# Two-layer transformer trunk: dilated and causal attention, convolutional gated feed-forward

A Trainium2 kernel in Tile, and a series of changes to it. Each change is traced through the code, then its result is given.

The kernel runs two transformer layers over 256 tokens, the first with dilated and the second with causal attention, each followed by an output projection and a feed-forward block with a three-tap convolution and a Silu gate. `Stream` loads weight units by DMA and splits each into a `hi` part on ScalarE and a `lo` part on VectorE or GpSimd, and `mm3` sums three TensorE products per 128-row block in PSUM. The work is cut into turns: `turn` emits the tables `first`, `pre` and `post` around one block of matmuls, `mid` is emitted inside the block, and `at` queues each attention step for a later turn. Tiles of one name share `bufs` slots, and Tile derives the semaphores and slot releases from the written order, which `tc.manual_schedule()` keeps on each engine.

## The inputs

The reference program's inputs, by name, type and shape:

~~~text
x: float32 [1, 256, 1024]
attn_norm: float32 [2, 1024]
a_w_qkv: float32 [1, 1024, 9216]
a_q_norm: float32 [1, 3, 64]
a_k_norm: float32 [1, 3, 64]
a_w_o: float32 [1, 1024, 1024]
b_w_qkv: float32 [1, 1024, 3072]
b_q_norm: float32 [1, 64]
b_k_norm: float32 [1, 64]
b_w_o: float32 [1, 1024, 1024]
ffn_norm: float32 [2, 1024]
ffn_w_up: float32 [2, 1024, 5632]
ffn_conv_w: float32 [2, 3, 5632]
ffn_conv_b: float32 [2, 5632]
ffn_w_down: float32 [2, 2816, 1024]
~~~

## The kernel

This version passes the check below.

~~~python
from contextlib import ExitStack
import numpy as np
import concourse.bass as bass
import concourse.tile as tile
from concourse import mybir
from concourse.masks import make_identity
from concourse._compat import with_exitstack
F32 = mybir.dt.float32
F32R = mybir.dt.float32r
I32 = mybir.dt.int32
AF = mybir.ActivationFunctionType
ALU = mybir.AluOpType
AX = mybir.AxisListType
P = 128
D = 1024
S = 256
NH = 16
HD = 64
NG = 3
DFF = 2816
NFB = DFF // P
PK = 8 + 128 + 128 + 2 * 8 * NFB
EPS = 1e-6
HS = 4
SW = HS * HD
NSEC = NH // HS
NEG = -1.0e30
PAIRS = ((128, 1), (512, 4), (2048, 16))
RAW, WB, QB, TB, AHEAD = 4, 8, 5, 6, 5
WARM = 4
SPARE = {152 + 3 * i + 2 for i in range(6)}
OUT_UNITS = ((0, 0), (0, 1), (1, 0), (1, 1), (0, 2), (1, 2), (0, 3), (1, 3))
OUT_ORDER = (((1, 0, 0, 1), (1, 1, 0, 1), (2, 0, 2, 3), (0, 1, 2), (1, 0, 4, 5), (0, 0, 6), (0, 0, 7), (0, 1, 3), (1, 1, 4),
              (1, 1, 5), (0, 1, 6), (0, 1, 7)),
             tuple((1, 0, u) for u in range(8)) + tuple((int(u < 6), 1, u) for u in range(8)))
def r32(ap):
    return ap.bitcast(F32)
class Stream:
    def __init__(self, nc, pool, srcs, spare):
        self.nc, self.pool, self.srcs, self.spare = nc, pool, srcs, spare
        self.raw, self.parts = [], []
        self.taken = self.free = self.done = 0
        self.gone = set()
    def load(self, n=RAW):
        while len(self.raw) < min(len(self.srcs), self.done + n):
            src = self.srcs[len(self.raw)]
            t = self.pool.tile(list(src.shape), F32, name="raw", bufs=RAW)
            if len(src.shape) > 3 and src.shape[2] > 1:
                for i in range(src.shape[1]):
                    self.nc.sync.dma_start(t[:, i], src[:, i])
            else:
                self.nc.sync.dma_start(t, src)
            self.raw.append(t)
    def start(self, n=1):
        for _ in range(n):
            if len(self.parts) < min(len(self.srcs), self.free + WB):
                raw = self.raw[len(self.parts)]
                hi = self.pool.tile(list(raw.shape), F32R, name="whi", bufs=WB)
                lo = self.pool.tile(list(raw.shape), F32R, name="wlo", bufs=WB)
                self.nc.scalar.activation(hi, raw, AF.Copy)
                self.parts.append((hi, lo))
    def finish(self, n=WB):
        while self.done < len(self.parts) and n > 0:
            n -= 1
            hi, lo = self.parts[self.done]
            e = self.nc.gpsimd if self.done in self.spare else self.nc.vector
            e.tensor_sub(lo, self.raw[self.done], r32(hi))
            self.done += 1
            self.load()
    def pump(self, n=1):
        self.start(n)
        self.finish()
    def take(self, n):
        while len(self.parts) < self.taken + n:
            k = len(self.parts)
            self.pump()
            assert len(self.parts) > k
        self.taken += n
        return [(i, *self.parts[i]) for i in range(self.taken - n, self.taken)]
    def release(self, *units):
        self.gone.update(u[0] for u in units)
        while self.free in self.gone:
            self.free += 1
@with_exitstack
def trunk_kernel(ctx, tc, x, a_w_qkv, a_w_o, b_w_qkv, b_w_o, ffn_norm, ffn_w_up, ffn_w_down, gains, pack, mask_a, mask_b,
                 out):
    nc = tc.nc
    cp = ctx.enter_context(tc.tile_pool(name="cp", bufs=1))
    wp = ctx.enter_context(tc.tile_pool(name="wp", bufs=1))
    bp = ctx.enter_context(tc.tile_pool(name="bp", bufs=1))
    sp = ctx.enter_context(tc.tile_pool(name="sp", bufs=1))
    ps = ctx.enter_context(tc.tile_pool(name="ps", bufs=1, space=bass.MemoryType.PSUM))
    ctx.enter_context(tc.manual_schedule())
    def qkv_cols(w, k0, nk, c0, n, stride):
        row = w.shape[1]
        return bass.AP(tensor=w.tensor, offset=w.offset + k0 * P * row + c0,
                       ap=[[row, P], [P * row, nk], [stride, n], [1, SW]])
    def qkv_units(w, ng):
        h3 = ng * NH * HD
        for sec in range(NSEC):
            for g in range(ng):
                c0 = g * NH * HD + sec * SW
                yield from (qkv_cols(w, 2 * u, 2, c0, 2, h3) for u in range(4))
            c0 = 2 * h3 + sec * SW
            if ng == 3:
                yield from (qkv_cols(w, 2 * u, 2, c0, 2, NH * HD) for u in range(4))
                c0 += 2 * NH * HD
            yield from (qkv_cols(w, 4 * u, 4, c0, 1, SW) for u in range(2))
    def out_units(w):
        wv = w.rearrange("(k p) n -> p k n", p=P)
        for n, u in OUT_UNITS:
            yield wv[:, 2 * u:2 * u + 2, n * 512:(n + 1) * 512]
    NPAIR = NFB // 2
    NT = 3
    DOWNS = {f: (2 * f - 4, 2 * f - 3) for f in range(2, NPAIR - NT + 2)}
    def ffn_units(l):
        wu = ffn_w_up[l].rearrange("(k p) n -> p k n", p=P)
        wd = ffn_w_down[l].rearrange("(b p) n -> p b n", p=P)
        for f in range(NPAIR):
            for j in range(2):
                c0 = j * DFF + f * 2 * P
                yield from (wu[:, 4 * h:4 * h + 4, c0:c0 + 2 * P] for h in range(2))
            yield from (wd[:, b, :] for b in DOWNS.get(f, ()))
        for b in range(NFB - 2 * NT, NFB):
            yield wd[:, b, :]
    ws = Stream(nc, wp, [u for l, (q, ng, o) in enumerate(((a_w_qkv[0], NG, a_w_o[0]), (b_w_qkv[0], 1, b_w_o[0])))
                         for it in (qkv_units(q, ng), out_units(o), ffn_units(l)) for u in it], SPARE)
    now = [0]
    first, pre, mid, post = {}, {}, {}, {}
    def at(table, dt, fn, *args):
        table.setdefault(now[0] + dt, []).append((fn, args))
    def turn(fn, pump=2):
        t = now[0]
        ws.start(min(pump, 1 if len(ws.parts) - ws.taken >= AHEAD else 2))
        for f, a in first.pop(t, ()):
            f(*a)
        ws.finish(1)
        for f, a in pre.pop(t, ()):
            f(*a)
        ws.finish()
        if fn is not None:
            fn()
        for f, a in post.pop(t, ()):
            f(*a)
        now[0] += 1
    xr = cp.tile([P, 2, D], F32, name="xr")
    def gain_row(l):
        g = cp.tile([P, D], F32, name="gain", bufs=1)
        nc.gpsimd.dma_start(g, ffn_norm[l:l + 1, :].to_broadcast([P, D]))
        return g
    def load_classes(c, h):
        cols = slice(h * 512, (h + 1) * 512)
        for a in range(2):
            nc.sync.dma_start(xr[a * 64:(a + 1) * 64, c, cols],
                              x[0].rearrange("(i a c) d -> a c i d", a=2, c=2)[a, c, :, cols])
    gn = cp.tile([P, 2, 8], F32, name="gn")
    load_classes(0, 0)
    nc.gpsimd.dma_start(gn, gains.rearrange("p (l k) -> p l k", l=2))
    ident = cp.tile([P, P], F32, name="ident")
    make_identity(nc, ident)
    ws.load(2)
    load_classes(0, 1)
    ws.load(4)
    for h in range(2):
        load_classes(1, h)
    pk = cp.tile([P, PK], F32, name="pk")
    nc.gpsimd.dma_start(pk, pack)
    mA = cp.tile([P, 768], F32, name="mA")
    nc.gpsimd.dma_start(mA, mask_a)
    mB = cp.tile([P, 384], F32, name="mB")
    nc.gpsimd.dma_start(mB, mask_b)
    gcol = pk[:, 0:8].rearrange("p (j g) -> p j g", j=2)
    tabs = [pk[:, 8 + 64 * l:72 + 64 * l].rearrange("p (c j d) -> p c j d", c=2, j=2) for l in range(2)]
    gbf = pk[:, 136:264].rearrange("p (m d) -> p m d", d=16)
    cwT = [pk[:, 264 + l * 176:440 + l * 176] for l in range(2)]
    CG = cp.tile([P, 2, 4, 2, 16], F32, name="CG")
    SG = cp.tile([P, 2, 4, 2, 16], F32, name="SG")
    for tab, m0, m1 in ((tabs[0], 0, 6), (tabs[1], 6, 8)):
        for c in range(2):
            n = m1 - m0
            g = gbf[:, m0:m1]
            o = CG[:, c].rearrange("p g j d -> p (g j) d")[:, m0:m1]
            nc.gpsimd.tensor_mul(o, tab[:, c, 0:1, :].to_broadcast([P, n, 16]), g)
            o = SG[:, c].rearrange("p g j d -> p (g j) d")[:, m0:m1]
            nc.gpsimd.tensor_mul(o[:, :, 0:8], tab[:, c, 1:2, 0:8].to_broadcast([P, n, 8]), g[:, :, 8:16])
            nc.gpsimd.tensor_mul(o[:, :, 8:16], tab[:, c, 1:2, 8:16].to_broadcast([P, n, 8]), g[:, :, 0:8])
    gqk = cp.tile([P, 4], F32, name="gqk")
    nc.gpsimd.tensor_mul(gqk, gcol[:, 0, :], gcol[:, 1, :])
    nc.gpsimd.memset(gqk[0:16, :], 1.0)
    nc.gpsimd.memset(gqk[64:80, :], 1.0)
    MAGIC = 1597463007.0
    def rsqrt_pool(ssq, scale, keep=None):
        e = nc.gpsimd
        n = ssq.shape[-1]
        def new(name, dt=F32):
            return sp.tile([P, 2 * HS], dt, name=name, bufs=2)[:, 0:n]
        v = new("rs_v")
        e.tensor_scalar(v, ssq, scale, EPS, op0=ALU.mult, op1=ALU.add)
        yi = new("rs_y", I32)
        e.tensor_scalar(yi, v.bitcast(I32), -0.5, MAGIC, op0=ALU.mult, op1=ALU.add)
        y = yi.bitcast(F32)
        for cubic in (True, False):
            t, s = new("rs_t"), new("rs_s")
            y2 = new("rs_y2") if cubic or keep is None else keep
            e.tensor_mul(t, y, y)
            e.tensor_mul(t, t, v)
            if cubic:
                e.tensor_scalar(s, t, 0.375, -1.25, op0=ALU.mult, op1=ALU.add)
                e.tensor_mul(s, s, t)
                e.tensor_scalar(s, s, 1.875, None, op0=ALU.add)
            else:
                e.tensor_scalar(s, t, -0.5, 1.5, op0=ALU.mult, op1=ALU.add)
            e.tensor_mul(y2, s, y)
            y = y2
        return y
    def rsqrt_rows(acc, scale):
        w = sp.tile([P, 4], F32, name="rn_v", bufs=2)
        nc.vector.tensor_scalar(w[:, 0:1], acc[:, 0:1], 64 * scale, 64 * EPS, op0=ALU.mult, op1=ALU.add)
        nc.vector.scalar_tensor_tensor(w[:, 1:2], acc[:, 1:2], 64 * scale, w[:, 0:1], op0=ALU.mult, op1=ALU.add)
        yi = sp.tile([P, 1], I32, name="rn_i", bufs=2)
        nc.vector.tensor_scalar(yi, w[:, 1:2].bitcast(I32), -0.5, MAGIC - 2.0 ** 31, op0=ALU.mult, op1=ALU.add)
        nc.vector.tensor_scalar_mul(w[:, 2:3], w[:, 1:2], 0.25)
        nc.vector.tensor_scalar_mul(w[:, 3:4], w[:, 1:2], 0.0625)
        y = yi.bitcast(F32)
        for i in range(3):
            t = sp.tile([P, 1], F32, name="rn_t", bufs=2)
            nc.vector.scalar_tensor_tensor(t, y, w[:, i + 1:i + 2], y, op0=ALU.mult, op1=ALU.mult)
            y2 = sp.tile([P, 1], F32, name="rn_y" if i < 2 else "rn_r", bufs=2 if i < 2 else 4)
            nc.vector.scalar_tensor_tensor(y2, t, -3.0, y, op0=ALU.add, op1=ALU.mult)
            y = y2
        return y
    class Norm:
        def __init__(self, dst, c):
            self.dst, self.c = dst, c
            self.acc = sp.tile([P, 2], F32, name="nacc", bufs=2)
        def square(self, h):
            junk = sp.tile([P, 512], F32, name="sq", bufs=2)
            nc.scalar.activation(junk, xr[:, self.c, h * 512:(h + 1) * 512], AF.Square,
                                 accum_out=self.acc[:, h:h + 1])
        def flip(self, src, name="acc", bufs=3):
            t = ps.tile([P, 512], F32, name=name, bufs=bufs)
            for k in range(4):
                nc.tensor.transpose(t[:, k * P:(k + 1) * P], src[:, k * P:(k + 1) * P], ident)
            return t
    class FullNorm(Norm):
        def __init__(self, dst, c, gain):
            super().__init__(dst, c)
            self.gain = gain
        def scale(self):
            r = rsqrt_rows(self.acc, 1.0 / D)
            self.xn = []
            for h in range(2):
                xn = bp.tile([P, 512], F32, name="qk", bufs=4)
                sl = slice(h * 512, (h + 1) * 512)
                nc.vector.scalar_tensor_tensor(xn, xr[:, self.c, sl], r, self.gain[:, sl], op0=ALU.mult, op1=ALU.mult)
                self.xn.append(xn)
        def transpose(self, h):
            split_T(self.dst, h * 4, 4, self.c, self.flip(self.xn[h]))
    class LateNorm(Norm):
        def __init__(self, dst, c, gain):
            super().__init__(dst, c)
            self.gain = gain
        def scale(self, pool=False):
            if pool:
                s = sp.tile([P, 1], F32, name="rn_s", bufs=2)
                nc.gpsimd.tensor_add(s, self.acc[:, 0:1], self.acc[:, 1:2])
                self.r = rsqrt_pool(s, 1.0 / D, sp.tile([P, 1], F32, name="rn_r", bufs=4))
            else:
                self.r = rsqrt_rows(self.acc, 1.0 / D)
        def transpose(self, h):
            t = self.flip(xr[:, self.c, h * 512:(h + 1) * 512], ("S", "PT")[self.c], 2)
            xg = bp.tile([P, 512], F32, name="qk", bufs=4)
            g = self.gain[:, h * 4:h * 4 + 4, None].to_broadcast([P, 4, P])
            nc.vector.tensor_mul(xg.rearrange("p (k t) -> p k t", k=4), t.rearrange("p (k t) -> p k t", k=4), g)
            split_T(self.dst, h * 4, 4, self.c, xg)
    def split_T(dst, k0, nk, c, src_ps, spread=False):
        if spread:
            d = dst[:, k0:k0 + nk].rearrange("p k j (i a c) -> p j c k a i", a=2, c=2)[:, :, c]
            hi, lo = d[:, 0], d[:, 1]
            s = src_ps[:, 0:nk * P].rearrange("p (k a i) -> p k a i", a=2, i=64)
        else:
            cs = slice(c * P, (c + 1) * P)
            hi, lo = dst[:, k0:k0 + nk, 0, cs], dst[:, k0:k0 + nk, 1, cs]
            s = src_ps[:, 0:nk * P].rearrange("p (k t) -> p k t", t=P)
        nc.scalar.activation(hi, s, AF.Copy)
        nc.vector.tensor_sub(lo, s, r32(hi))
    def new_T():
        return cp.tile([P, 8, 2, S], F32R, name="xT", bufs=2)
    def new_acc():
        return ps.tile([P, 512], F32, name="acc", bufs=3)
    def mm3(acc, T, k, c, hi, lo, first, last):
        cs = slice(c * P, (c + 1) * P)
        nc.tensor.matmul(acc, T[:, k, 0, cs], hi, start=first, stop=False)
        nc.tensor.matmul(acc, T[:, k, 1, cs], hi, start=False, stop=False)
        nc.tensor.matmul(acc, T[:, k, 0, cs], lo, start=False, stop=last)
    def attention(xT, norms, ng, g0, mask):
        dil = ng == 3
        moff = 3 * P if dil else P
        aT = new_T()
        def product(n, done):
            nk = 4 // n
            nu = 8 // nk
            box = {}
            def part(c, u):
                def go():
                    if c == 0:
                        box[u] = ws.take(2)
                    if u == 0:
                        box["acc"] = new_acc()
                    for i, (_, hi, lo) in enumerate(box[u]):
                        if i == 1:
                            for f, a in mid.pop(now[0], ()):
                                f(*a)
                        for kk in range(nk):
                            k = (u + i) * nk + kk
                            mm3(box["acc"][:, 0:n * SW], xT, k, c, hi[:, kk].rearrange("p j n -> p (j n)"),
                                lo[:, kk].rearrange("p j n -> p (j n)"), k == 0, k == 7)
                    if c == 1:
                        ws.release(*box[u])
                    if u + 2 == nu:
                        done(c, box["acc"])
                return go
            for c in range(2):
                for u in range(0, nu, 2):
                    yield part(c, u)
        def qk_block(g, res):
            res.append(None)
            def done(c, acc):
                qk = bp.tile([P, 512], F32, name="qk", bufs=4)
                nc.scalar.activation(qk, acc, AF.Copy, scale=norms[c].r)
                sq = sp.tile([P, 512], F32, name="sq", bufs=2)
                nc.scalar.activation(sq, acc, AF.Square, scale=norms[c].r)
                at(first, 1, head_sums, c, qk, sq)
            def head_sums(c, qk, sq):
                ssq = sp.tile([P, 8], F32, name="qssq", bufs=2)
                nc.vector.tensor_reduce(ssq, sq.rearrange("p (h d) -> p h d", d=HD), axis=AX.X, op=ALU.add)
                at(pre, 1, rotate, c, qk, rsqrt_pool(ssq, 1.0 / HD))
            def rotate(c, qk, rs):
                t3 = qk.rearrange("p (h d) -> p h d", d=HD)
                nc.vector.tensor_mul(t3, t3, rs[:, :, None].to_broadcast([P, 8, HD]))
                t4 = qk.rearrange("p (j h d) -> p j h d", j=2, d=HD)
                ra = sp.tile([P, 2, HS, 16], F32, name="ra", bufs=1)
                rb = sp.tile([P, 2, HS, 16], F32, name="rb", bufs=1)
                cg = CG[:, c, g0 + g]
                sg = SG[:, c, g0 + g]
                nc.vector.tensor_mul(ra, t4[:, :, :, 0:16], cg[:, :, None, :].to_broadcast([P, 2, HS, 16]))
                for lo_, hi_ in ((0, 8), (8, 0)):
                    nc.vector.tensor_mul(rb[:, :, :, lo_:lo_ + 8], t4[:, :, :, hi_:hi_ + 8],
                                         sg[:, :, None, lo_:lo_ + 8].to_broadcast([P, 2, HS, 8]))
                nc.vector.tensor_add(t4[:, :, :, 0:16], ra, rb)
                at(post, 1, transpose, c, qk)
            def transpose(c, qk):
                if c == 0:
                    if dil and g > 0:
                        res[g] = [bp.tile([P, 2, 2, P], F32R, name="t0", bufs=TB) for _ in range(2)]
                    elif dil:
                        res[g] = [bp.tile([P, 2, 2, S], F32R, name="kT", bufs=QB) for _ in range(2)]
                    else:
                        res[g] = (bp.tile([P, 2, 2, P], F32R, name="t0", bufs=TB),
                                  bp.tile([P, 2, 2, P], F32R, name="t0", bufs=TB),
                                  bp.tile([P, 2, 2, S], F32R, name="kT", bufs=QB))
                tp = new_acc()
                for i in range(4):
                    nc.tensor.transpose(tp[:, i * P:(i + 1) * P], qk[:, i * P:(i + 1) * P], ident)
                q = tp[:, 0:2 * P].rearrange("p (r t) -> p r t", r=2)
                k = tp[:, 2 * P:4 * P].rearrange("p (r t) -> p r t", r=2)
                gk = gqk[:, g0 + g:g0 + g + 1]
                cs = slice(c * P, (c + 1) * P)
                copies, subs = [], []
                def plain(t0):
                    copies.extend(((r32(t0[:, 0]), q, 1.0), (r32(t0[:, 1]), k, gk)))
                def split(hi, lo, src, scale):
                    copies.append((hi, src, 1.0 if scale is None else scale))
                    subs.append((hi, lo, src, scale))
                if dil and g > 0:
                    plain(res[g][c])
                elif dil:
                    qT, kT = res[g]
                    split(kT[:, :, 0, cs], kT[:, :, 1, cs], k, gk)
                    split(qT[:, :, 0, cs], qT[:, :, 1, cs], q, None)
                else:
                    t0, q1, kT = res[g]
                    split(kT[:, :, 0, cs], kT[:, :, 1, cs], k, gk)
                    if c == 0:
                        plain(t0)
                    else:
                        split(q1[:, 0], q1[:, 1], q, None)
                for o, src, scale in copies:
                    nc.scalar.activation(o, src, AF.Copy, scale=scale)
                at(first, 1, second_parts, subs)
            def second_parts(subs):
                for hi, lo, src, scale in subs:
                    if scale is None:
                        nc.vector.tensor_sub(lo, src, r32(hi))
                    else:
                        nc.vector.scalar_tensor_tensor(lo, src, scale, r32(hi), op0=ALU.mult, op1=ALU.subtract)
            yield from product(2, done)
        def v_block(n, res):
            def done(c, acc):
                rt = norms[c].r
                if n == 2 or not dil:
                    res[c] = [bp.tile([P, SW], F32, name="v1", bufs=4)]
                    nc.scalar.activation(res[c][0], acc[:, 0:SW], AF.Copy, scale=rt)
                if n == 2:
                    t = bp.tile([P, 2, SW], F32, name="v2", bufs=3)
                    res[c].append(t)
                    for a in range(2):
                        r = slice(a * 64, (a + 1) * 64)
                        nc.scalar.activation(t[r, a], acc[r, SW:2 * SW], AF.Copy, scale=rt[r])
                elif dil:
                    t = res[c][1]
                    for a in range(2):
                        r = slice(a * 64, (a + 1) * 64)
                        nc.scalar.activation(t[64 - a * 64:128 - a * 64, a], acc[r, 0:SW], AF.Copy, scale=rt[r])
            yield from product(n, done)
        O = {}
        def step_A(sec, c, heads, qkT, v):
            S2 = [ps.tile([P, 512], F32, name="S", bufs=2) for _ in range(2)]
            n = 3 * P if dil else (c + 1) * P
            cs = slice(c * P, (c + 1) * P)
            parts = ((0, 0), (1, 0), (0, 1))
            for i in range(0, len(heads), 2):
                two = [(S2[h % 2], i // 2 * n, slice(h % 2 * HD, h % 2 * HD + HD), h // 2) for h in heads[i:i + 2]]
                if not dil and c == 0:
                    t0 = qkT[0][0]
                    for s2, o, rows, pr in two:
                        nc.tensor.matmul(s2[:, o:o + n], r32(t0[rows, 0, pr]), r32(t0[rows, 1, pr]),
                                         start=True, stop=True)
                    continue
                for a, b in parts:
                    for s2, o, rows, pr in two:
                        q = qkT[0][0][rows, pr, a, cs] if dil else qkT[0][1][rows, a, pr]
                        k = qkT[0][-1][rows, pr, b]
                        nc.tensor.matmul(s2[:, o:o + S], q, k, start=(a + b == 0), stop=(b == 1))
                if dil:
                    for a in range(2):
                        r = slice(a * 64, (a + 1) * 64)
                        for j in range(2):
                            t = qkT[1 + (a + j) % 2][c]
                            for s2, o, rows, pr in two:
                                oj = o + S + j * 64
                                nc.tensor.matmul(s2[r, oj:oj + 64], r32(t[rows, 0, pr, r]), r32(t[rows, 1, pr, r]),
                                                 start=True, stop=True)
            at(first, 1, step_E, sec, c, heads, v, S2, n)
        def step_E(sec, c, heads, v, S2, n):
            den = sp.tile([P, 4], F32, name="den", bufs=2)
            sm = bp.tile([P, 768], F32, name="sm", bufs=2)
            mx = sp.tile([P, 4], F32, name="mx", bufs=2)
            nb_ = sp.tile([P, 4], F32, name="nbias", bufs=2)
            for i, h in enumerate(heads):
                sl = slice(i * n, (i + 1) * n)
                o = i // 2 * n
                nc.vector.tensor_tensor_reduce(
                    out=sm[:, sl], in0=S2[h % 2][:, o:o + n], in1=mask[:, c * moff:c * moff + n], op0=ALU.add,
                    op1=ALU.max, scale=1.0, scalar=-3.0e38, accum_out=mx[:, i:i + 1])
                nc.vector.tensor_scalar_mul(nb_[:, i:i + 1], mx[:, i:i + 1], -(HD ** -0.5))
                nc.scalar.activation(sm[:, sl], sm[:, sl], AF.Exp, bias=nb_[:, i:i + 1], scale=HD ** -0.5,
                                     accum_out=den[:, i:i + 1])
            at(first, 1, step_R, heads, sm, den, n)
            at(post, 1 if dil or sec < NSEC - 1 else 2, step_T, sec, c, heads, v, sm, n)
        def step_R(heads, sm, den, n):
            rd = sp.tile([P, 4], F32, name="rd", bufs=2)
            nc.vector.reciprocal(rd[:, 0:len(heads)], den[:, 0:len(heads)])
            for i in range(len(heads)):
                sl = slice(i * n, (i + 1) * n)
                nc.vector.tensor_scalar(sm[:, sl], sm[:, sl], rd[:, i:i + 1], None, op0=ALU.mult)
        def step_T(sec, c, heads, v, sm, n):
            tot = n * len(heads)
            Tp = [ps.tile([P, 512], F32, name="PT", bufs=2) for _ in range((tot + 511) // 512)]
            for b in range(tot // P):
                o = b % 4 * P
                nc.tensor.transpose(Tp[b // 4][:, o:o + P], sm[:, b * P:(b + 1) * P], ident)
            at(pre, 1, step_V, sec, c, heads, v, Tp, tot)
        def step_V(sec, c, heads, v, Tp, tot):
            pT = bp.tile([P, 768], F32, name="pT", bufs=2)
            for i, t in enumerate(Tp):
                w = min(512, tot - i * 512)
                nc.scalar.activation(pT[:, i * 512:i * 512 + w], t[:, 0:w], AF.Copy)
            at(post, 1, step_C, sec, c, heads, v, pT)
        def step_C(sec, c, heads, v, pT):
            if heads[0] == 0:
                O[sec, c] = ps.tile([P, 512], F32, name="O", bufs=1)
            nblk = 3 if dil else c + 1
            for i in range(0, len(heads), 2):
                blocks = [(b, slice(0, P), v[b][0]) for b in range(2 if dil else nblk)]
                if dil:
                    blocks[1:1] = [(2, slice(a * 64, a * 64 + 64), v[c][1][:, a]) for a in range(2)]
                for n, (b, q, vb) in enumerate(blocks):
                    for j, h in enumerate(heads[i:i + 2]):
                        o, p = h // 2 * P, ((i + j) * nblk + b) * P
                        nc.tensor.matmul(O[sec, c][j * HD:(j + 1) * HD, o + q.start:o + q.stop],
                                         vb[:, h * HD:(h + 1) * HD], pT[:, p + q.start:p + q.stop],
                                         start=(n == 0), stop=(n == len(blocks) - 1))
            if heads[-1] == HS - 1:
                at(first, 1, split_T, aT, sec * 2, 2, c, O[sec, c], dil)
        if dil:
            plan = [(13, 0, (0, 1)), (17, 0, (2, 3)), (22, 1, (0, 1)), (26, 1, (2, 3))]
            last = [(13, 0, (0, 1)), (14, 0, (2, 3)), (15, 1, (0, 1)), (16, 1, (2, 3))]
        else:
            plan = [(5, 0, (0, 1, 2, 3)), (7, 1, (0, 1)), (9, 1, (2, 3))]
            last = [(5, 0, (0, 1, 2, 3)), (9, 1, (0, 1)), (11, 1, (2, 3))]
        pumps = (0, 0) + 8 * (1,) if dil else (2, 0, 0, 2, 1, 2)
        for sec in range(NSEC):
            qk, v = [], [None, None]
            for s, c, heads in (plan if sec < NSEC - 1 else last):
                at(post, s + (1 if sec == 0 and ng == 1 and c == 1 else 0), step_A, sec, c, heads, qk, v)
            gens = [qk_block(g, qk) for g in range(ng)] + ([v_block(2, v)] if ng == 3 else []) + [v_block(1, v)]
            fns = [fn for gen in gens for fn in gen]
            lead = []
            if sec == 0:
                lead = fns[0:2] + (fns[4:5] if ng == 1 else [])
                fns = lead + fns[2:4] + fns[len(lead) + 2:]
            for i, fn in enumerate(fns):
                turn(fn, pumps[i] if sec == 0 and i < len(pumps) else 2)
        return aT
    def out_proj(l, aT, dst):
        gain = gain_row(l)
        acc, units = {}, {}
        norms = [FullNorm(dst, c, gain) for c in range(2)]
        def piece(c, *idx):
            def go():
                for n, u in idx:
                    if c == 0:
                        units[n, u] = ws.take(1)[0]
                    _, hi, lo = units[n, u]
                    if u == 0:
                        acc[c, n] = ps.tile([P, 512], F32, name="acc" if c == 0 else "S", bufs=3 - c)
                    for kk in range(2):
                        k = 2 * u + kk
                        mm3(acc[c, n], aT, k, c, hi[:, kk], lo[:, kk], k == 0, k == 7)
                    if c == 1:
                        ws.release(units[n, u])
                    if u == 3:
                        sl = xr[:, c, n * 512:(n + 1) * 512]
                        nc.vector.tensor_add(sl, acc[c, n], sl)
                        norms[c].square(n)
                        if n == 1:
                            norms[c].scale()
                            if c == 0:
                                at(post, 3, norms[c].transpose, 0)
                                at(post, 3, norms[c].transpose, 1)
            return go
        for pump, c, *us in OUT_ORDER[l]:
            turn(piece(c, *(OUT_UNITS[u] for u in us)), pump)
        at(mid, 1, norms[1].transpose, 0)
        at(post, 1, norms[1].transpose, 1)
    def ffn(xT, l, end):
        cw = cwT[l]
        dacc = []
        acts, dw = {}, {}
        st0 = [{"acc": ps.tile([P, 512], F32, name="PT", bufs=2)} for _ in range(2)]
        box = {}
        def first_up(c, j):
            def go():
                if c == 0:
                    box[j] = ws.take(2)
                if j == 0:
                    box["acc"] = new_acc()
                acc = box["acc"]
                for k in range(8):
                    if k == 4:
                        for f, a in mid.pop(now[0], ()):
                            f(*a)
                    _, hi, lo = box[j][k // 4]
                    mm3(acc[:, j * S:(j + 1) * S], xT, k, c, hi[:, k % 4], lo[:, k % 4], k == 0, k == 7)
                if c == 1:
                    ws.release(*box[j])
                if j == 1:
                    u = bp.tile([P, 512], F32, name="qk", bufs=4)
                    nc.scalar.activation(u, acc, AF.Copy)
                    at(post, 1, flip, c, u)
            return go
        def flip(c, u):
            for j in range(2):
                for e in range(2):
                    o = e * S + c * P
                    nc.tensor.transpose(st0[j]["acc"][:, o:o + P], u[:, j * S + e * P:j * S + e * P + P], ident)
            if c == 1:
                for j in range(2):
                    st0[j]["t"] = bp.tile([P, 512], F32, name="qk", bufs=4)
                    at(pre, 1 + 2 * j, conv, 0, j, st0[j])
        def up(f, j, e, st):
            def go():
                if e == 0:
                    st["u"], st["acc"] = ws.take(2), new_acc()
                    st["t"] = bp.tile([P, 512], F32, name="qk", bufs=4)
                o = st["acc"][:, e * S:(e + 1) * S]
                for k in range(8):
                    _, hi, lo = st["u"][k // 4]
                    es = slice(e * P, (e + 1) * P)
                    nc.tensor.matmul(o, hi[:, k % 4, es], xT[:, k, 0], start=(k == 0), stop=False)
                    nc.tensor.matmul(o, hi[:, k % 4, es], xT[:, k, 1], start=False, stop=False)
                    nc.tensor.matmul(o, lo[:, k % 4, es], xT[:, k, 0], start=False, stop=(k == 7))
                if e == 1:
                    ws.release(*st["u"])
                    at(first if f == NPAIR - 1 and j else pre, 1, conv, f, j, st)
            return go
        def conv(f, j, st):
            t = st["t"]
            us = [st["acc"][:, e * S:(e + 1) * S] for e in range(2)]
            ts = [t[:, e * S:(e + 1) * S] for e in range(2)]
            bs = [j * NFB + 2 * f + e for e in range(2)]
            for u, o, b in zip(us, ts, bs):
                nc.scalar.activation(o, u, AF.Identity, bias=cw[:, 132 + b:133 + b], scale=cw[:, 88 + b:89 + b])
            for d, first_tap in ((1, 44), (2, 0)):
                for u, o, b in zip(us, ts, bs):
                    nc.vector.scalar_tensor_tensor(o[:, d:S], u[:, 0:S - d], cw[:, first_tap + b:first_tap + b + 1],
                                                   o[:, d:S], op0=ALU.mult, op1=ALU.add)
            if j == 0:
                nc.scalar.activation(st["t"], st["t"], AF.Silu)
                acts[f] = st["t"]
            else:
                g = acts[f]
                nc.vector.tensor_mul(g, g, st["t"])
                ah = bp.tile([P, 2, 512], F32R, name="kT", bufs=QB)
                nc.scalar.activation(ah[:, 0], g, AF.Copy)
                nc.vector.tensor_sub(ah[:, 1], g, r32(ah[:, 0]))
                acts[f] = ah
        def down(b, c, ns=(0, 1)):
            f, e = divmod(b, 2)
            cs = slice(e * S + c * P, e * S + (c + 1) * P)
            if not dacc:
                dacc.extend([ps.tile([P, 512], F32, name=t, bufs=2) for _ in range(2)] for t in ("S", "PT"))
            if b not in dw:
                dw[b] = ws.take(1)[0]
            _, hi, lo = dw[b]
            for n in ns:
                o = dacc[c][n]
                sl = slice(n * 512, (n + 1) * 512)
                nc.tensor.matmul(o, acts[f][:, 0, cs], hi[:, sl], start=(b == 0), stop=False)
                nc.tensor.matmul(o, acts[f][:, 1, cs], hi[:, sl], start=False, stop=False)
                nc.tensor.matmul(o, acts[f][:, 0, cs], lo[:, sl], start=False, stop=(b == NFB - 1))
            if c == 1 and ns[-1] == 1:
                ws.release(dw[b])
        def downs(b):
            def go():
                for c in range(2):
                    down(b, c)
            return go
        for c in range(2):
            for j in range(2):
                turn(first_up(c, j), 2 * c)
        for f in range(1, NPAIR):
            for j in range(2):
                st = {}
                for e in range(2):
                    turn(up(f, j, e, st), 1 if f == 1 and (j, e) != (1, 0) else 2)
                    if j == 1 and f in DOWNS:
                        turn(downs(DOWNS[f][e]))
        rest = list(range(NFB - 2 * NT, NFB))
        def tail(c, bs, ns):
            def go():
                for b in bs:
                    down(b, c, ns)
                if bs[-1] == NFB - 1:
                    for n in ns:
                        sl = slice(n * 512, (n + 1) * 512)
                        nc.vector.tensor_add(xr[:, c, sl], dacc[c][n], xr[:, c, sl])
                        end(c, n)
            return go
        for pump, c, b, *ns in ((1, 0, 0, 0, 1), (1, 0, 2, 0, 1), (0, 1, 0, 0, 1), (2, 0, 4, 0), (1, 0, 4, 1),
                                (0, 1, 2, 0, 1), (0, 1, 4, 0), (0, 1, 4, 1)):
            turn(tail(c, rest[b:b + 2], ns), pump)
    xT = new_T()
    norms = [LateNorm(xT, c, gn[:, 0]) for c in range(2)]
    def ready(n):
        for h in range(2):
            n.transpose(h)
    def start(n):
        for h in range(2):
            n.square(h)
        n.scale(n.c == 0)
    warm = ps.tile([P, 512], F32, name="PT", bufs=2)
    nc.scalar.activation(sp.tile([P, 512], F32, name="sq", bufs=2)[:, 0:P], ident, AF.Copy)
    for i in range(WARM):
        nc.tensor.matmul(warm[:, 0:P], ident, ident, start=True, stop=True)
    ws.start(1)
    norms[0].transpose(0)
    for i in range(WARM):
        nc.tensor.matmul(warm[:, 0:P], ident, ident, start=True, stop=True)
    ws.pump(1)
    def chunk0():
        norms[0].transpose(1)
        ws.pump(2)
        start(norms[0])
    at(mid, 0, chunk0)
    at(mid, 1, norms[1].transpose, 0)
    at(mid, 1, ws.start)
    at(mid, 1, norms[1].transpose, 1)
    at(mid, 1, ws.finish)
    at(pre, 2, start, norms[1])
    aT = attention(xT, norms, NG, 0, mA)
    for c in range(2):
        nc.gpsimd.dma_start(xr[:, c, :], x[0, c * P:(c + 1) * P, :])
    xT = new_T()
    out_proj(0, aT, xT)
    xT2 = new_T()
    norms2 = [LateNorm(xT2, c, gn[:, 1]) for c in range(2)]
    def end0(c, n):
        norms2[c].square(n)
        if n == 1:
            norms2[c].scale(True)
            if c == 0:
                at(post, 1, ready, norms2[0])
    ffn(xT, 0, end0)
    at(pre, 2, ready, norms2[1])
    aT = attention(xT2, norms2, 1, 3, mB)
    xT = new_T()
    out_proj(1, aT, xT)
    def end1(c, n):
        sl = slice(n * 512, (n + 1) * 512)
        nc.sync.dma_start(out[0, c * P:(c + 1) * P, sl], xr[:, c, sl])
    ffn(xT, 1, end1)
_INS = ["x", "a_w_qkv", "a_w_o", "b_w_qkv", "b_w_o", "ffn_norm", "ffn_w_up", "ffn_w_down"]
def _gains(norm):
    return norm.reshape(-1, P).T
def _rope():
    f = np.float32
    inv = f(500000.0) ** (-np.arange(0, 16, 2, dtype=f) / f(16))
    ang = np.arange(S, dtype=f)[:, None] * inv.astype(f)[None, :]
    cos, sin = np.cos(ang).astype(f), np.sin(ang).astype(f)
    return np.stack([np.concatenate([cos, cos], 1), np.concatenate([-sin, sin], 1)], 1)
def _pack(a_q_norm, a_k_norm, b_q_norm, b_k_norm, ffn_conv_w, ffn_conv_b):
    g = np.stack([np.concatenate([a_q_norm[0], b_q_norm]), np.concatenate([a_k_norm[0], b_k_norm])])
    col = np.tile(g.transpose(2, 0, 1).reshape(HD, 8), (2, 1))
    rope = _rope().reshape(S, 32)
    tab = [r.reshape(2, P, 32).transpose(1, 0, 2).reshape(P, 64) for r in (rope[_classes()], rope)]
    rows = np.broadcast_to(g[:, :, 0:16].transpose(1, 0, 2).reshape(1, 128), (P, 128))
    taps = np.concatenate([ffn_conv_w, ffn_conv_b[:, None]], 1).reshape(2, 4 * 2 * NFB, P)
    return np.concatenate([col, *tab, rows, taps[0].T, taps[1].T], 1)
def _classes():
    return np.concatenate([np.arange(r, S, 4) for r in (0, 2, 1, 3)])
def _constants():
    f = np.float32
    t = np.arange(S)[:, None]
    s = np.arange(S)[None, :]
    d = t - s
    ms = [np.where((d >= 0) & (d % dil == 0) & (d <= w), f(0), f(NEG)).astype(f) for w, dil in PAIRS]
    o = _classes()
    mask_a = []
    for c in range(2):
        q = o[c * P:(c + 1) * P]
        mask_a.append(ms[0][q][:, o])
        A, B = q[:64], q[64:]
        mask_a.append(np.block([[ms[1][A][:, A], ms[2][A][:, A]], [ms[2][B][:, B], ms[1][B][:, B]]]))
    mask_a = np.concatenate(mask_a, 1)
    caus = np.where(d >= 0, f(0), f(NEG)).astype(f)
    mask_b = np.concatenate([caus[:P, :P], caus[P:, :]], 1)
    return {"mask_a": mask_a, "mask_b": mask_b}
def kernel(**inputs):
    import concourse.bacc as _bacc
    from concourse.bass_utils import run_bass_kernel_spmd as _run
    nc = _bacc.Bacc("TRN2", target_bir_lowering=False, num_devices=1)
    arrays, args = {}, []
    inputs = {k: np.asarray(v) for k, v in inputs.items()}
    small = ("a_q_norm", "a_k_norm", "b_q_norm", "b_k_norm", "ffn_conv_w", "ffn_conv_b")
    more = {"gains": _gains(inputs["attn_norm"]), "pack": _pack(*(inputs[k] for k in small)), **_constants()}
    for name in _INS + list(more):
        a = np.ascontiguousarray(more[name] if name in more else inputs[name])
        arrays[f"in_{name}_dram"] = a
        args.append(nc.dram_tensor(f"in_{name}_dram", a.shape, mybir.dt.from_np(a.dtype), kind="ExternalInput").ap())
    args.append(nc.dram_tensor("out_0_dram", (1, S, D), F32, kind="ExternalOutput").ap())
    with tile.TileContext(nc) as tc:
        trunk_kernel(tc, *args)
    r = _run(nc, [arrays], core_ids=[0])
    return r.results[0]["out_0_dram"]
~~~

## The check

Each version is built for the chip and then run in the instruction-level simulator with its race detector on. The run must end, and the outputs must be finite and agree with the reference within bounds. A version can fail by a data race (a PSUM bank conflict among them), a semaphore race, a deadlock, NaN or inf, wrong values, a read of memory that it has not written, or a refusal by the build. The simulator fills memory that was never written with NaN and refuses most reads of bytes that still belong to an earlier tile. Tile gives a tile its slot at its first write; tiles of one tag take their slots in the order in which the code first writes them, while other ready work may be reordered; a deadlock over slots is found when the kernel is built.

## Change 1, to the kernel above

~~~diff
--- before.py
+++ after.py
@@ -83,7 +83,7 @@
             self.free += 1
 @with_exitstack
 def trunk_kernel(ctx, tc, x, a_w_qkv, a_w_o, b_w_qkv, b_w_o, ffn_norm, ffn_w_up, ffn_w_down, gains, pack, mask_a, mask_b,
-                 out):
+                 x_t, out):
     nc = tc.nc
     cp = ctx.enter_context(tc.tile_pool(name="cp", bufs=1))
     wp = ctx.enter_context(tc.tile_pool(name="wp", bufs=1))
@@ -148,21 +148,26 @@
         g = cp.tile([P, D], F32, name="gain", bufs=1)
         nc.gpsimd.dma_start(g, ffn_norm[l:l + 1, :].to_broadcast([P, D]))
         return g
-    def load_classes(c, h):
-        cols = slice(h * 512, (h + 1) * 512)
+    def load_classes(c):
         for a in range(2):
-            nc.sync.dma_start(xr[a * 64:(a + 1) * 64, c, cols],
-                              x[0].rearrange("(i a c) d -> a c i d", a=2, c=2)[a, c, :, cols])
+            nc.sync.dma_start(xr[a * 64:(a + 1) * 64, c, :], x[0].rearrange("(i a c) d -> a c i d", a=2, c=2)[a, c])
+    def load_T(c, h):
+        t = bp.tile([P, 512], F32, name="qk", bufs=4)
+        nc.sync.dma_start(t, x_t[:, c, h * 512:(h + 1) * 512])
+        x_T[c, h] = t
+    x_T = {}
     gn = cp.tile([P, 2, 8], F32, name="gn")
-    load_classes(0, 0)
     nc.gpsimd.dma_start(gn, gains.rearrange("p (l k) -> p l k", l=2))
+    load_T(0, 0)
     ident = cp.tile([P, P], F32, name="ident")
     make_identity(nc, ident)
     ws.load(2)
-    load_classes(0, 1)
+    load_T(0, 1)
+    load_classes(0)
     ws.load(4)
     for h in range(2):
-        load_classes(1, h)
+        load_T(1, h)
+    load_classes(1)
     pk = cp.tile([P, PK], F32, name="pk")
     nc.gpsimd.dma_start(pk, pack)
     mA = cp.tile([P, 768], F32, name="mA")
@@ -268,7 +273,8 @@
             else:
                 self.r = rsqrt_rows(self.acc, 1.0 / D)
         def transpose(self, h):
-            t = self.flip(xr[:, self.c, h * 512:(h + 1) * 512], ("S", "PT")[self.c], 2)
+            self.take(h, self.flip(xr[:, self.c, h * 512:(h + 1) * 512], ("S", "PT")[self.c], 2))
+        def take(self, h, t):
             xg = bp.tile([P, 512], F32, name="qk", bufs=4)
             g = self.gain[:, h * 4:h * 4 + 4, None].to_broadcast([P, 4, P])
             nc.vector.tensor_mul(xg.rearrange("p (k t) -> p k t", k=4), t.rearrange("p (k t) -> p k t", k=4), g)
@@ -674,19 +680,17 @@
     nc.scalar.activation(sp.tile([P, 512], F32, name="sq", bufs=2)[:, 0:P], ident, AF.Copy)
     for i in range(WARM):
         nc.tensor.matmul(warm[:, 0:P], ident, ident, start=True, stop=True)
+    norms[0].take(0, x_T[0, 0])
     ws.start(1)
-    norms[0].transpose(0)
-    for i in range(WARM):
-        nc.tensor.matmul(warm[:, 0:P], ident, ident, start=True, stop=True)
     ws.pump(1)
     def chunk0():
-        norms[0].transpose(1)
+        norms[0].take(1, x_T[0, 1])
         ws.pump(2)
         start(norms[0])
     at(mid, 0, chunk0)
-    at(mid, 1, norms[1].transpose, 0)
+    at(mid, 1, norms[1].take, 0, x_T[1, 0])
     at(mid, 1, ws.start)
-    at(mid, 1, norms[1].transpose, 1)
+    at(mid, 1, norms[1].take, 1, x_T[1, 1])
     at(mid, 1, ws.finish)
     at(pre, 2, start, norms[1])
     aT = attention(xT, norms, NG, 0, mA)
@@ -712,6 +716,8 @@
         nc.sync.dma_start(out[0, c * P:(c + 1) * P, sl], xr[:, c, sl])
     ffn(xT, 1, end1)
 _INS = ["x", "a_w_qkv", "a_w_o", "b_w_qkv", "b_w_o", "ffn_norm", "ffn_w_up", "ffn_w_down"]
+def _transposed(x):
+    return x[0][_classes()].reshape(2, P, 8, P).transpose(3, 0, 2, 1).reshape(P, 2, 8 * P)
 def _gains(norm):
     return norm.reshape(-1, P).T
 def _rope():
@@ -754,7 +760,7 @@
     arrays, args = {}, []
     inputs = {k: np.asarray(v) for k, v in inputs.items()}
     small = ("a_q_norm", "a_k_norm", "b_q_norm", "b_k_norm", "ffn_conv_w", "ffn_conv_b")
-    more = {"gains": _gains(inputs["attn_norm"]), "pack": _pack(*(inputs[k] for k in small)), **_constants()}
+    more = {"gains": _gains(inputs["attn_norm"]), "pack": _pack(*(inputs[k] for k in small)), **_constants(), "x_t": _transposed(inputs["x"])}
     for name in _INS + list(more):
         a = np.ascontiguousarray(more[name] if name in more else inputs[name])
         arrays[f"in_{name}_dram"] = a
~~~

The change has the host supply `x_t`, a transposed copy of `x`, loads it into four "qk" tiles, and replaces the PE transposes of the first layer's input with `take` on those tiles. Two things are to be checked: whether a "qk" slot is free for `xg` while all four `x_T` tiles await their reads, and whether `_transposed` gives the block and token order that `take` expects.

The tag "qk" has `bufs=4`. The first four "qk" tiles to be written are the targets of `nc.sync.dma_start(t, x_t[:, c, h * 512:(h + 1) * 512])`, all four emitted during set-up, so they hold all four slots. The only reader of each is the `nc.vector.tensor_mul` in `take`, and that instruction is also the first write of `xg`, a fifth "qk" tile.

So `norms[0].take(0, x_T[0, 0])` needs a slot before its multiply can run. The slot of `x_T[0, 0]` is released only after this same multiply has read it. The other three are released only by the multiplies of later `take` calls, and each of those needs a new "qk" slot too. Four are held, one is wanted, and none can be released. Weight loading stops behind it: the `tensor_sub` that would free a `raw` slot for the fifth load follows on VectorE.

`_transposed` yields feature, chunk, block, token; `_classes` puts residues 0 and 2 in chunk 0, as `load_classes` does. The order is right, but the build deadlocks on the slots.

Verdict: it deadlocks.

Result: the version deadlocked.

~~~text
DeadlockException: Deadlock detected!
Tile qk_138 (needed by I-139, InstTensorTensor from kernel.py::280) is waiting for a slot of tag 'qk' (without tag= or offset=, a tile's tag is its name) of pool 'bp' (bufs=4); all of that tag's slots are held by qk_100, qk_75, qk_88, qk_98.
Tile raw_149 (needed by I-150, InstDMACopy from kernel.py::50) is waiting for a slot of tag 'raw' (without tag= or offset=, a tile's tag is its name) of pool 'wp' (bufs=4); all of that tag's slots are held by raw_82, raw_85, raw_92, raw_95.
If the tiles on a line above must be live at the same time, raise bufs= for their tag or give some of them another tag.
  line 769, in kernel: with tile.TileContext(nc) as tc:
~~~

## Change 2, to the kernel above

~~~diff
--- before.py
+++ after.py
@@ -28,7 +28,6 @@
 PAIRS = ((128, 1), (512, 4), (2048, 16))
 RAW, WB, QB, TB, AHEAD = 4, 8, 5, 6, 5
 WARM = 4
-SPARE = {152 + 3 * i + 2 for i in range(6)}
 OUT_UNITS = ((0, 0), (0, 1), (1, 0), (1, 1), (0, 2), (1, 2), (0, 3), (1, 3))
 OUT_ORDER = (((1, 0, 0, 1), (1, 1, 0, 1), (2, 0, 2, 3), (0, 1, 2), (1, 0, 4, 5), (0, 0, 6), (0, 0, 7), (0, 1, 3), (1, 1, 4),
               (1, 1, 5), (0, 1, 6), (0, 1, 7)),
@@ -36,8 +35,8 @@
 def r32(ap):
     return ap.bitcast(F32)
 class Stream:
-    def __init__(self, nc, pool, srcs, spare):
-        self.nc, self.pool, self.srcs, self.spare = nc, pool, srcs, spare
+    def __init__(self, nc, pool, srcs):
+        self.nc, self.pool, self.srcs = nc, pool, srcs
         self.raw, self.parts = [], []
         self.taken = self.free = self.done = 0
         self.gone = set()
@@ -63,8 +62,7 @@
         while self.done < len(self.parts) and n > 0:
             n -= 1
             hi, lo = self.parts[self.done]
-            e = self.nc.gpsimd if self.done in self.spare else self.nc.vector
-            e.tensor_sub(lo, self.raw[self.done], r32(hi))
+            self.nc.vector.tensor_sub(lo, self.raw[self.done], r32(hi))
             self.done += 1
             self.load()
     def pump(self, n=1):
@@ -124,7 +122,7 @@
         for b in range(NFB - 2 * NT, NFB):
             yield wd[:, b, :]
     ws = Stream(nc, wp, [u for l, (q, ng, o) in enumerate(((a_w_qkv[0], NG, a_w_o[0]), (b_w_qkv[0], 1, b_w_o[0])))
-                         for it in (qkv_units(q, ng), out_units(o), ffn_units(l)) for u in it], SPARE)
+                         for it in (qkv_units(q, ng), out_units(o), ffn_units(l)) for u in it])
     now = [0]
     first, pre, mid, post = {}, {}, {}, {}
     def at(table, dt, fn, *args):
@@ -366,34 +364,28 @@
                 k = tp[:, 2 * P:4 * P].rearrange("p (r t) -> p r t", r=2)
                 gk = gqk[:, g0 + g:g0 + g + 1]
                 cs = slice(c * P, (c + 1) * P)
-                copies, subs = [], []
                 def plain(t0):
-                    copies.extend(((r32(t0[:, 0]), q, 1.0), (r32(t0[:, 1]), k, gk)))
-                def split(hi, lo, src, scale):
-                    copies.append((hi, src, 1.0 if scale is None else scale))
-                    subs.append((hi, lo, src, scale))
+                    nc.scalar.activation(r32(t0[:, 0]), q, AF.Copy)
+                    nc.scalar.activation(r32(t0[:, 1]), k, AF.Copy, scale=gk)
+                def split_q(hi, lo):
+                    nc.scalar.activation(hi, q, AF.Copy)
+                    nc.vector.tensor_sub(lo, q, r32(hi))
+                def split_k(hi, lo):
+                    nc.scalar.activation(hi, k, AF.Copy, scale=gk)
+                    nc.vector.scalar_tensor_tensor(lo, k, gk, r32(hi), op0=ALU.mult, op1=ALU.subtract)
                 if dil and g > 0:
                     plain(res[g][c])
                 elif dil:
                     qT, kT = res[g]
-                    split(kT[:, :, 0, cs], kT[:, :, 1, cs], k, gk)
-                    split(qT[:, :, 0, cs], qT[:, :, 1, cs], q, None)
+                    split_k(kT[:, :, 0, cs], kT[:, :, 1, cs])
+                    split_q(qT[:, :, 0, cs], qT[:, :, 1, cs])
                 else:
                     t0, q1, kT = res[g]
-                    split(kT[:, :, 0, cs], kT[:, :, 1, cs], k, gk)
+                    split_k(kT[:, :, 0, cs], kT[:, :, 1, cs])
                     if c == 0:
                         plain(t0)
                     else:
-                        split(q1[:, 0], q1[:, 1], q, None)
-                for o, src, scale in copies:
-                    nc.scalar.activation(o, src, AF.Copy, scale=scale)
-                at(first, 1, second_parts, subs)
-            def second_parts(subs):
-                for hi, lo, src, scale in subs:
-                    if scale is None:
-                        nc.vector.tensor_sub(lo, src, r32(hi))
-                    else:
-                        nc.vector.scalar_tensor_tensor(lo, src, scale, r32(hi), op0=ALU.mult, op1=ALU.subtract)
+                        split_q(q1[:, 0], q1[:, 1])
             yield from product(2, done)
         def v_block(n, res):
             def done(c, acc):
@@ -457,7 +449,7 @@
                 nc.scalar.activation(sm[:, sl], sm[:, sl], AF.Exp, bias=nb_[:, i:i + 1], scale=HD ** -0.5,
                                      accum_out=den[:, i:i + 1])
             at(first, 1, step_R, heads, sm, den, n)
-            at(post, 1 if dil or sec < NSEC - 1 else 2, step_T, sec, c, heads, v, sm, n)
+            at(post, 2, step_T, sec, c, heads, v, sm, n)
         def step_R(heads, sm, den, n):
             rd = sp.tile([P, 4], F32, name="rd", bufs=2)
             nc.vector.reciprocal(rd[:, 0:len(heads)], den[:, 0:len(heads)])
~~~

The change puts every weight subtraction on VectorE, emits the q/k `hi` and `lo` parts together inside `transpose`, and always queues `step_T` two turns after `step_E`. Two things are to be checked: whether the two `sm` slots suffice for the last dilated section's consecutive `step_E` calls, and whether `split_T` writes that section's `aT` blocks before `out_proj` reads them.

The last dilated section has 18 turns. `last` puts `step_A` in `post` of turns 13 to 16, hence `step_E` in `first` of turns 14 to 17. Each `step_E` writes a new `sm` (`bufs=2`), last read by the transposes of `step_T`. With `at(post, 2, step_T, sec, c, heads, v, sm, n)` the first `step_T` stands in `post` of turn 16. The third `step_E`, in `first` of turn 16, finds both slots held by turns 14 and 15, and VectorE stops there.

In `post` of turn 16 the fourth `step_A`, queued at the section's start, precedes that `step_T`. It needs two "S" slots of two, both held by the third `step_A` until the third `step_E` reads them. TensorE keeps the written order, so the transposes wait behind `step_A`, `step_A` behind `step_E`, and `step_E` behind the transposes. Weight subtractions queued behind it on VectorE free no `raw` slot either.

`split_T` for chunk 1 stands in `first` of turn 22, and `out_proj` first reads blocks 6 and 7 in turn 23. That place holds, but the circle comes earlier.

Verdict: it deadlocks.

Result: the version deadlocked.

~~~text
DeadlockException: Deadlock detected!
Tile sm_3428 (needed by I-3431, InstCustomDveAnt from kernel.py::445) is waiting for a slot of tag 'sm' (without tag= or offset=, a tile's tag is its name) of pool 'bp' (bufs=2); all of that tag's slots are held by sm_3314, sm_3372.
Tile raw_3438 (needed by I-3439, InstDMACopy from kernel.py::51) is waiting for a slot of tag 'raw' (without tag= or offset=, a tile's tag is its name) of pool 'wp' (bufs=4); all of that tag's slots are held by raw_3232, raw_3263, raw_3382, raw_3385.
Tile S_3467 (needed by I-3469, InstMatmult from kernel.py::426) is waiting for a slot of tag 'S' (without tag= or offset=, a tile's tag is its name) of pool 'ps' (bufs=2); all of that tag's slots are held by S_3404, S_3405.
[cut]
~~~

## Change 3, to the kernel above

~~~diff
--- before.py
+++ after.py
@@ -456,8 +456,8 @@
                 nc.vector.tensor_scalar_mul(nb_[:, i:i + 1], mx[:, i:i + 1], -(HD ** -0.5))
                 nc.scalar.activation(sm[:, sl], sm[:, sl], AF.Exp, bias=nb_[:, i:i + 1], scale=HD ** -0.5,
                                      accum_out=den[:, i:i + 1])
-            at(first, 1, step_R, heads, sm, den, n)
-            at(post, 1 if dil or sec < NSEC - 1 else 2, step_T, sec, c, heads, v, sm, n)
+            at(pre, 1, step_R, heads, sm, den, n)
+            at(post, 1, step_T, sec, c, heads, v, sm, n)
         def step_R(heads, sm, den, n):
             rd = sp.tile([P, 4], F32, name="rd", bufs=2)
             nc.vector.reciprocal(rd[:, 0:len(heads)], den[:, 0:len(heads)])
~~~

The change moves `step_R` from the `first` table to `pre` and queues `step_T` one turn after `step_E` in every section, including the last undilated one. Two things are to be checked: whether `step_T` transposes `sm` only after `step_R` has scaled it, and whether the last readers of `den` and `sm` come before the `step_E` that reuses their slots.

A `step_E` in turn t queues `step_R` for `pre` and `step_T` for `post` of turn t+1. `turn` pops `first`, then `pre`, calls `fn()`, and pops `post`. The in-place `tensor_scalar` on `sm` is therefore written before the transposes that read `sm`, in every section, and Tile makes TensorE wait for VectorE.

`den` and `sm` have two slots each. The tightest run is the last dilated section, with `step_E` in turns 14 to 17. Turn 14's `den` is last read in `pre` of 15 and its `sm` in `post` of 15, both ahead of `first` of 16, which reuses them. Turn 15's `step_E` now precedes that `step_R`, but takes the slot of turn 9, whose `step_T` was in `post` of 10. In the last undilated section `step_E` stands in turns 6, 10 and 12; turn 12 reuses turn 6's slot, read in `post` of 7.

Its earlier `step_C` writes "O" (`bufs=1`) in `post` of 9, after `split_T` read the previous one in `first` of 8. `split_T` runs in turns 10 and 16, and `out_proj` reads those blocks in 12 and 20.

Verdict: it passes the check.

Result: the version passed the check.

## Change 4, to the kernel above

~~~diff
--- before.py
+++ after.py
@@ -36,8 +36,8 @@
 def r32(ap):
     return ap.bitcast(F32)
 class Stream:
-    def __init__(self, nc, pool, srcs, spare):
-        self.nc, self.pool, self.srcs, self.spare = nc, pool, srcs, spare
+    def __init__(self, nc, pool, srcs):
+        self.nc, self.pool, self.srcs = nc, pool, srcs
         self.raw, self.parts = [], []
         self.taken = self.free = self.done = 0
         self.gone = set()
@@ -63,8 +63,7 @@
         while self.done < len(self.parts) and n > 0:
             n -= 1
             hi, lo = self.parts[self.done]
-            e = self.nc.gpsimd if self.done in self.spare else self.nc.vector
-            e.tensor_sub(lo, self.raw[self.done], r32(hi))
+            self.nc.vector.tensor_sub(lo, self.raw[self.done], r32(hi))
             self.done += 1
             self.load()
     def pump(self, n=1):
@@ -124,7 +123,7 @@
         for b in range(NFB - 2 * NT, NFB):
             yield wd[:, b, :]
     ws = Stream(nc, wp, [u for l, (q, ng, o) in enumerate(((a_w_qkv[0], NG, a_w_o[0]), (b_w_qkv[0], 1, b_w_o[0])))
-                         for it in (qkv_units(q, ng), out_units(o), ffn_units(l)) for u in it], SPARE)
+                         for it in (qkv_units(q, ng), out_units(o), ffn_units(l)) for u in it])
     now = [0]
     first, pre, mid, post = {}, {}, {}, {}
     def at(table, dt, fn, *args):
@@ -366,34 +365,28 @@
                 k = tp[:, 2 * P:4 * P].rearrange("p (r t) -> p r t", r=2)
                 gk = gqk[:, g0 + g:g0 + g + 1]
                 cs = slice(c * P, (c + 1) * P)
-                copies, subs = [], []
                 def plain(t0):
-                    copies.extend(((r32(t0[:, 0]), q, 1.0), (r32(t0[:, 1]), k, gk)))
-                def split(hi, lo, src, scale):
-                    copies.append((hi, src, 1.0 if scale is None else scale))
-                    subs.append((hi, lo, src, scale))
+                    nc.scalar.activation(r32(t0[:, 0]), q, AF.Copy)
+                    nc.scalar.activation(r32(t0[:, 1]), k, AF.Copy, scale=gk)
+                def split_q(hi, lo):
+                    nc.scalar.activation(hi, q, AF.Copy)
+                    nc.vector.tensor_sub(lo, q, r32(hi))
+                def split_k(hi, lo):
+                    nc.scalar.activation(hi, k, AF.Copy, scale=gk)
+                    nc.vector.scalar_tensor_tensor(lo, k, gk, r32(hi), op0=ALU.mult, op1=ALU.subtract)
                 if dil and g > 0:
                     plain(res[g][c])
                 elif dil:
                     qT, kT = res[g]
-                    split(kT[:, :, 0, cs], kT[:, :, 1, cs], k, gk)
-                    split(qT[:, :, 0, cs], qT[:, :, 1, cs], q, None)
+                    split_k(kT[:, :, 0, cs], kT[:, :, 1, cs])
+                    split_q(qT[:, :, 0, cs], qT[:, :, 1, cs])
                 else:
                     t0, q1, kT = res[g]
-                    split(kT[:, :, 0, cs], kT[:, :, 1, cs], k, gk)
+                    split_k(kT[:, :, 0, cs], kT[:, :, 1, cs])
                     if c == 0:
                         plain(t0)
                     else:
-                        split(q1[:, 0], q1[:, 1], q, None)
-                for o, src, scale in copies:
-                    nc.scalar.activation(o, src, AF.Copy, scale=scale)
-                at(first, 1, second_parts, subs)
-            def second_parts(subs):
-                for hi, lo, src, scale in subs:
-                    if scale is None:
-                        nc.vector.tensor_sub(lo, src, r32(hi))
-                    else:
-                        nc.vector.scalar_tensor_tensor(lo, src, scale, r32(hi), op0=ALU.mult, op1=ALU.subtract)
+                        split_q(q1[:, 0], q1[:, 1])
             yield from product(2, done)
         def v_block(n, res):
             def done(c, acc):
@@ -457,7 +450,7 @@
                 nc.scalar.activation(sm[:, sl], sm[:, sl], AF.Exp, bias=nb_[:, i:i + 1], scale=HD ** -0.5,
                                      accum_out=den[:, i:i + 1])
             at(first, 1, step_R, heads, sm, den, n)
-            at(post, 1 if dil or sec < NSEC - 1 else 2, step_T, sec, c, heads, v, sm, n)
+            at(post, 2, step_T, sec, c, heads, v, sm, n)
         def step_R(heads, sm, den, n):
             rd = sp.tile([P, 4], F32, name="rd", bufs=2)
             nc.vector.reciprocal(rd[:, 0:len(heads)], den[:, 0:len(heads)])
@@ -644,7 +637,7 @@
             for j in range(2):
                 st = {}
                 for e in range(2):
-                    turn(up(f, j, e, st), 1 if f == 1 and (j, e) != (1, 0) else 2)
+                    turn(up(f, j, e, st), 1 if f == 1 else 2)
                     if j == 1 and f in DOWNS:
                         turn(downs(DOWNS[f][e]))
         rest = list(range(NFB - 2 * NT, NFB))
@@ -684,10 +677,7 @@
         ws.pump(2)
         start(norms[0])
     at(mid, 0, chunk0)
-    at(mid, 1, norms[1].transpose, 0)
-    at(mid, 1, ws.start)
-    at(mid, 1, norms[1].transpose, 1)
-    at(mid, 1, ws.finish)
+    at(mid, 1, ready, norms[1])
     at(pre, 2, start, norms[1])
     aT = attention(xT, norms, NG, 0, mA)
     for c in range(2):
~~~

The change drops the GpSimd weight subtractions, splits q/k inside `transpose`, queues `step_T` two turns after every `step_E`, and removes a few early weight starts. Two things are to be checked: whether an `sm` slot is released for each `step_E` of the last dilated section, and whether `ws.take` still obtains its units in the turns that now start fewer.

`step_E` takes one `sm` tile (`bufs=2`) per call, and in the last dilated section the calls stand in `first` of turns 14, 15, 16 and 17. The release of an `sm` depends on the transposes of its `step_T`, now in `post` two turns on: turn 14's tile is read in `post` of turn 16. The call in `first` of 16 comes before that, with both slots taken, so its `tensor_tensor_reduce` blocks VectorE.

Nothing behind it can free a slot. `post` of 16 lists `step_A` for `(16, 1, (2, 3))` ahead of `step_T`, because it was queued when the section began. Its matmuls need both "S" slots, held by turn 15's scores, whose reader is the blocked reduce. `tc.manual_schedule()` keeps the written order on TensorE, so the transposes never start. `raw` slots also stay held, since the weight `tensor_sub` calls queue on VectorE.

For `ws.take`, `ws.start(1)`, `ws.pump(1)` and `ws.pump(2)` give four units before turn 1 takes units 2 and 3. Later shortages are pumped inside `take`, with at most four units taken and not yet released against `WB` of 8 in the changed turns. That place holds; the `sm` circle deadlocks the build.

Verdict: it deadlocks.

Result: the version deadlocked.

~~~text
DeadlockException: Deadlock detected!
Tile sm_3428 (needed by I-3431, InstCustomDveAnt from kernel.py::446) is waiting for a slot of tag 'sm' (without tag= or offset=, a tile's tag is its name) of pool 'bp' (bufs=2); all of that tag's slots are held by sm_3314, sm_3372.
Tile raw_3438 (needed by I-3439, InstDMACopy from kernel.py::52) is waiting for a slot of tag 'raw' (without tag= or offset=, a tile's tag is its name) of pool 'wp' (bufs=4); all of that tag's slots are held by raw_3232, raw_3263, raw_3382, raw_3385.
Tile S_3467 (needed by I-3469, InstMatmult from kernel.py::427) is waiting for a slot of tag 'S' (without tag= or offset=, a tile's tag is its name) of pool 'ps' (bufs=2); all of that tag's slots are held by S_3404, S_3405.
[cut]
~~~
